# A change to a kernel

A Trainium2 kernel in Tile. Each change is traced through the code before it is run; then its result is given, and at the end why.

## The inputs

From the reference program:

~~~python
D_MODEL = 1024
BATCH = 1
SEQ = 512
DEPTH = 1
GRID_W = 64
CTX_LEN = 256
EPS = 1e-6
ROPE_THETA = 10000.0
Q_BLOCK = 128
DIFF_HEADS = 4
DIFF_HEAD_DIM = 64
DIFF_V_DIM = 2 * DIFF_HEAD_DIM
DIFF_WIDTH = DIFF_HEADS * DIFF_V_DIM
DIFF_SCALE = DIFF_HEAD_DIM ** -0.5
MLA_HEADS = 4
MLA_NOPE = 128
MLA_ROPE = 64
MLA_V = 128
MLA_Q_RANK = 256
MLA_KV_RANK = 128
MLA_WIDTH = MLA_HEADS * MLA_V
MLA_SCALE = (MLA_NOPE + MLA_ROPE) ** -0.5
MIX_WIDTH = DIFF_WIDTH + MLA_WIDTH
ROPE_PAIRS = DIFF_HEAD_DIM // 4
IN_SPLITS = (DIFF_HEADS * 2 * DIFF_HEAD_DIM,
             DIFF_HEADS * 2 * DIFF_HEAD_DIM,
             DIFF_HEADS * DIFF_V_DIM,
             MLA_Q_RANK,
             MLA_KV_RANK,
             MLA_ROPE)
IN_COLS = sum(IN_SPLITS)
N_EXPERTS = 32
TOP_K = 4
D_FF = 1024
SWIGLU_LIMIT = 7.0
SWIGLU_ALPHA = 1.702
MOE_BLOCK = 128
kernel_name = "hybrid_diffattn_mla_moe_dit_layer"
~~~

The reference program's inputs, by name, type and shape:

~~~text
x: float32 [1, 512, 1024]
c: float32 [1, 1024]
ctx: float32 [1, 256, 1024]
c_ctx: float32 [1024]
w_ada: float32 [1, 1024, 6144]
b_ada: float32 [1, 6144]
attn_norm_w: float32 [1, 1024]
w_in: float32 [1, 1024, 1984]
q_norm_w: float32 [1, 256]
kv_norm_w: float32 [1, 128]
w_uq: float32 [1, 256, 768]
w_ukv: float32 [1, 128, 1024]
lambda_q1: float32 [1, 64]
lambda_k1: float32 [1, 64]
lambda_q2: float32 [1, 64]
lambda_k2: float32 [1, 64]
subln_w: float32 [1, 128]
w_out: float32 [1, 1024, 1024]
ffn_norm_w: float32 [1, 1024]
router_w: float32 [1, 1024, 32]
router_b: float32 [1, 32]
w1: float32 [1, 32, 1024, 2048]
b1: float32 [1, 32, 2048]
w2: float32 [1, 32, 1024, 1024]
b2: float32 [1, 32, 1024]
final_norm_w: float32 [1024]
~~~

## The kernel

This version passes the check below. Parts that the changes do not touch are left out, as marked.

~~~python
from contextlib import ExitStack
import concourse.bass as bass
from concourse import mybir
F32 = mybir.dt.float32
F32R = mybir.dt.float32r
BF = mybir.dt.bfloat16
I32 = mybir.dt.int32
U32 = mybir.dt.uint32
AF = mybir.ActivationFunctionType
OP = mybir.AluOpType
AX = mybir.AxisListType
PSUM = bass.MemoryType.PSUM
DRAM = bass.MemoryType.DRAM
P = 128
NT = 4
NCT = 2
KT = 8
D = 1024
H = 4
NE = 32
NKT = NT + NCT
KEYS = NKT * P
EPS = 1e-6
LAM_INIT = 0.2
DIFF_SCALE = 64.0 ** -0.5
MLA_SCALE = 192.0 ** -0.5
LIMIT = 7.0
ALPHA = 1.702
NO_RANK = 65536.0
CAP = 128
RING_A, RING_B = 4, 7
PQ = 5
C_ID, C_IOTA, C_TRI, C_EXP, C_TOK, C_DUMP, C_PMOD, C_P, C_COS, C_SIN = 0, 128, 256, 384, 416, 420, 421, 422, 424, 552
C_COLS = 680
PROBE = None
def body(ctx, tc, x, ctxt, cc, w_ada, b_acol, b_arow, anw, w_d, w_m, qnw, kvw, w_uq, w_ukv, lams, subln, w_out,
         ffn_w, router_w, router_b, w1, b1, w2, b2, fin_w, cst, out):
    nc = tc.nc
    V, S, G, T, SP = nc.vector, nc.scalar, nc.gpsimd, nc.tensor, nc.sync
    def probe(name, ap):
        if PROBE is not None:
            PROBE(nc, name, ap)
    def bcast_row(ap, n):
        return bass.AP(tensor=ap.tensor, offset=ap.offset, ap=[[0, P], [1, n]])
    const = ctx.enter_context(tc.tile_pool(name="const", bufs=1))
    small = ctx.enter_context(tc.tile_pool(name="small", bufs=3))
    dram = ctx.enter_context(tc.tile_pool(name="dram", bufs=1, space=DRAM))
    hf_d = dram.tile([NT * P, D], F32, name="hf_d")
    acc_d = dram.tile([NT * P + P, D], F32, name="acc_d")
    def rsqrt(ss, n, scale):
        m = small.tile([P, n], F32, name="rs_m")
        V.tensor_scalar(m, ss, scale, EPS, op0=OP.mult, op1=OP.add)
        i = small.tile([P, n], I32, name="rs_i")
        V.tensor_scalar(i, m.bitcast(I32), 1, None, op0=OP.logical_shift_right)
        y = small.tile([P, n], F32, name="rs_y")
        V.tensor_scalar(y.bitcast(I32), i, -1.0, 1597463040.0, op0=OP.mult, op1=OP.add)
        t = small.tile([P, n], F32, name="rs_t")
        for _ in range(3):
            V.tensor_tensor(t, y, y, op=OP.mult)
            V.scalar_tensor_tensor(t, t, -0.5, m, op0=OP.mult, op1=OP.mult)
            V.scalar_tensor_tensor(y, t, 1.5, y, op0=OP.add, op1=OP.mult)
        return y
    def split(src, hi, lo, sub=None):
        S.copy(hi, src)
        (sub or V).tensor_tensor(lo, src, hi.bitcast(F32), op=OP.subtract)
    def mm3(o, lh, ll, rh, rl, start, stop):
        T.matmul(o, lh, rh, start=start, stop=False)
        T.matmul(o, lh, rl, start=False, stop=False)
        T.matmul(o, ll, rh, start=False, stop=stop)
    ccs = const.tile([P, KT, 2], F32, name="ccs")
    SP.dma_start(ccs, cc)
    K = const.tile([P, C_COLS], F32, name="K")
    SP.dma_start(K, cst)
    ident = K[:, C_ID:C_ID + P]
# ... lines 75 to 79 left out
    ones = const.tile([P, P], F32, name="ones")
    V.memset(ones, 1.0)
    cols = const.tile([P, 16 + KT + 2 + 1 + 1], F32, name="cols")
# ... lines 83 to 88 left out
    lamt = const.tile([P, 4, 64], F32, name="lamt")
    SP.dma_start(lamt.rearrange("p a b -> p (a b)"), bcast_row(lams, 256))
    nlam = const.tile([P, 1], F32, name="nlam")
    pro = ExitStack()
    ps = pro.enter_context(tc.tile_pool(name="ps", bufs=2, space=PSUM))
    def mix_tiles(name):
        m = pro.enter_context(tc.tile_pool(name=name, bufs=1, side="right"))
        return ([m.tile([P, NT * P], F32R, name=f"{name}h{i}") for i in range(H)],
                [m.tile([P, NT * P], F32R, name=f"{name}l{i}") for i in range(H)])
    mixh, mixl = mix_tiles("mixd")
    prj = ExitStack()
    pj = prj.enter_context(tc.tile_pool(name="pj", bufs=1, side="right"))
    hTh = [pj.tile([P, KEYS], F32R, name=f"hTh{k}") for k in range(KT)]
    hTl = [pj.tile([P, KEYS], F32R, name=f"hTl{k}") for k in range(KT)]
    st = ExitStack()
    sp_ = st.enter_context(tc.tile_pool(name="start", bufs=1))
    xt = sp_.tile([P, NKT, D], F32, name="xt")
# ... lines 106 to 109 left out
    for j in range(4):
        w = sp_.tile([P, KT, 512], F32, name="wa", bufs=2)
        SP.dma_start(w, w_ada[j])
        wa1.append(w)
    sil = const.tile([P, KT, 2], F32, name="sil")
    S.activation(sil, ccs, AF.Exp, scale=-1.0)
    V.tensor_scalar(sil, sil, 1.0, None, op0=OP.add)
    V.reciprocal(sil, sil)
    V.tensor_tensor(sil, sil, ccs, op=OP.mult)
    lsum = small.tile([P, 2], F32, name="lsum")
    ljunk = small.tile([P, 64], F32, name="ljunk")
# ... lines 121 to 123 left out
    lexp = small.tile([P, 2], F32, name="lexp")
# ... lines 125 to 127 left out
    sub8 = const.tile([P, 1], F32, name="sub8")
    V.tensor_scalar(sub8, subc, 1.0 - LAM_INIT, None, op0=OP.mult)
    ss = small.tile([P, NKT], F32, name="ss")
    for t in range(NKT):
        junk = sp_.tile([P, D], F32, name="junk", bufs=2)
# ... lines 133 to 136 left out
    pa = ps.tile([P, 16, 2], F32, name="pj")
# ... lines 138 to 142 left out
    mod = const.tile([P, 16, 2], F32, name="mod")
    V.tensor_tensor(mod, pa, bcol[:, :, None].to_broadcast([P, 16, 2]), op=OP.add)
    gsc = const.tile([P, KT, 2], F32, name="gsc")
    V.tensor_scalar(gsc, mod[:, 8:16, :], 1.0, None, op0=OP.add)
    V.tensor_tensor(gsc, gsc, anwc[:, :, None].to_broadcast([P, KT, 2]), op=OP.mult)
    for k in range(KT):
        for which, t0, n in ((0, 0, NT), (1, NT, NCT)):
            pt = ps.tile([P, 512], F32, name="tr")
            for t in range(n):
                T.transpose(pt[:, t * P:(t + 1) * P], xt[:, t0 + t, k * P:(k + 1) * P], ident)
            hv = sp_.tile([P, 512], F32, name="hv", bufs=3)
# ... lines 154 to 163 left out
    att = atx.enter_context(tc.tile_pool(name="att", bufs=1))
    def load_chunk(src, n):
        wh, wl = [], []
        for g in range(4):
            raw = pj.tile([P, 2, n], F32, name="craw", bufs=2, padded_shape=[P, 2, 448])
            SP.dma_start(raw, src[:, 2 * g:2 * g + 2, :])
            for k in range(2):
                a = pj.tile([P, n], F32R, name="cwh", bufs=9)
                b = pj.tile([P, n], F32R, name="cwl", bufs=9)
                split(raw[:, k, :], a, b)
                wh.append(a)
                wl.append(b)
        return wh, wl
    def project(o, t, wh, wl, c0, c1):
        ts = slice(t * P, (t + 1) * P)
        for k in range(KT):
            mm3(o, hTh[k][:, ts], hTl[k][:, ts], wh[k][:, c0:c1], wl[k][:, c0:c1], k == 0, k == KT - 1)
    def rope(src, nb, t, dst):
        def bc(v):
            return v[:, None, :, :].to_broadcast([P, nb, 2, 16])
        v5 = src.rearrange("p (b a h i) -> p b a h i", b=nb, a=2, h=2)
        t1 = att.tile([P, nb * 64], F32, name="rope1", bufs=2, padded_shape=[P, 256])
        t2 = att.tile([P, nb * 64], F32, name="rope2", bufs=2, padded_shape=[P, 256])
        a5 = t1.rearrange("p (b a h i) -> p b a h i", b=nb, a=2, h=2)
        b5 = t2.rearrange("p (b a h i) -> p b a h i", b=nb, a=2, h=2)
        for h in range(2):
            V.tensor_tensor(a5[:, :, :, h, :], v5[:, :, :, h, :], bc(cosv[:, t]), op=OP.mult)
            V.tensor_tensor(b5[:, :, :, h, :], v5[:, :, :, 1 - h, :], bc(sinv[:, t]), op=OP.mult)
        d6 = dst.rearrange("p b r (a h i) -> p b r a h i", a=2, h=2)
        for r in range(2):
            G.tensor_tensor(d6[:, :, r, :, 0, :], a5[:, :, :, 0, :], b5[:, :, :, 0, :], op=OP.subtract)
            G.tensor_tensor(d6[:, :, r, :, 1, :], a5[:, :, :, 1, :], b5[:, :, :, 1, :], op=OP.add)
    def twice(src, nb, dst, eng):
        v = src.rearrange("p (b i) -> p b i", b=nb)
        eng(dst, v[:, :, None, :].to_broadcast([P, nb, 2, 64]))
    def flat(ap):
        return ap.rearrange("p r i -> p (r i)")
    def stack_q(srcs, c, name, pool=None):
        A = (pool or att).tile([P, NT * P], F32R, name=name, bufs=2)
        pt = ps.tile([P, 512], F32, name="tr")
        for t in range(NT):
            T.transpose(pt[:, t * P:(t + 1) * P], flat(srcs[t]), ident)
        S.copy(A, pt)
        lo = slice(64, 128) if c == 0 else slice(0, 64)
        V.tensor_tensor(A[lo, :], pt[lo, :], A[lo, :].bitcast(F32), op=OP.subtract)
        return A
    def stack_k(srcs, c, B, Cl):
        r = slice(0, 64) if c == 0 else slice(64, 128)
        for t0, n in ((0, NT), (NT, NCT)):
            pt = ps.tile([P, 512], F32, name="tr")
            for t in range(n):
                T.transpose(pt[:, t * P:(t + 1) * P], flat(srcs[t0 + t]), ident)
            d = slice(t0 * P, (t0 + n) * P)
            S.copy(B[:, d], pt[:, :n * P])
            V.tensor_tensor(Cl[r, d], pt[r, :n * P], B[r, d].bitcast(F32), op=OP.subtract)
    KCH = ((0, 512), (512, KEYS))
    def softmax(sc, scale, name, bufs):
        mx = small.tile([P, 2], F32, name="mx")
        V.tensor_reduce(mx[:, 0:1], sc, axis=AX.X, op=OP.max)
        V.tensor_scalar(mx[:, 1:2], mx[:, 0:1], -scale, None, op0=OP.mult)
        e = att.tile([P, KEYS], F32, name=name, bufs=bufs)
        su = small.tile([P, 2], F32, name="su")
        S.activation(e, sc, AF.Exp, scale=scale, bias=mx[:, 1:2], accum_out=su[:, 0:1])
        V.reciprocal(su[:, 1:2], su[:, 0:1])
        return e, su
    def attend(pq, vh, vl):
        o = ps.tile([P, 512], F32, name="pj")
        for kt in range(NKT):
            pt = ps.tile([P, 512], F32, name="tr")
            for t in range(NT):
                T.transpose(pt[:, t * P:(t + 1) * P], pq[t][:, kt * P:(kt + 1) * P], ident)
            a = att.tile([P, 512], F32R, name="pth", bufs=3)
            b = att.tile([P, 512], F32R, name="ptl", bufs=3)
            split(pt, a, b)
            mm3(o, vh(kt), vl(kt), a, b, kt == 0, kt == NKT - 1)
        return o
    def diff_project(h):
        wh, wl = load_chunk(w_d[h], 384)
        r = att.tile([P, NKT, 4, 2, 64], F32, name="dqk", bufs=1)
        vh = att.tile([P, NKT, P], F32R, name="dvh", bufs=2)
        vl = att.tile([P, NKT, P], F32R, name="dvl", bufs=2)
        for t in range(NT):
            o = ps.tile([P, 512], F32, name="pj")
            project(o[:, :384], t, wh, wl, 0, 384)
            rope(o[:, 0:256], 4, t, r[:, t, :])
            split(o[:, 256:384], vh[:, t, :], vl[:, t, :])
        for t in range(NT, NKT):
            o = ps.tile([P, 512], F32, name="pj")
            project(o[:, :256], t, wh, wl, 128, 384)
            twice(o[:, 0:128], 2, r[:, t, 2:4], S.copy)
            split(o[:, 128:256], vh[:, t, :], vl[:, t, :])
        A, B = [], []
        Cl = att.tile([P, KEYS], F32R, name="dkl", bufs=2)
        for c in range(2):
            A.append(stack_q([r[:, t, c] for t in range(NT)], c, f"dqs{c}"))
            b = att.tile([P, KEYS], F32R, name=f"dks{c}", bufs=2)
            stack_k([r[:, t, 2 + c] for t in range(NKT)], c, b, Cl)
            B.append(b)
        return A, B, Cl, vh, vl
    def diff_attend(h, A, B, Cl, vh, vl):
        pq = []
        for t in range(NT):
            q = slice(t * P, (t + 1) * P)
            es = []
            for c in range(2):
                sc = ps.tile([P, KEYS], F32, name="sc")
                r = slice(0, 64) if c == 0 else slice(64, 128)
                for a, b in KCH:
                    T.matmul(sc[:, a:b], A[c][:, q], B[c][:, a:b], start=True, stop=False)
                    T.matmul(sc[:, a:b], A[c][r, q], Cl[r, a:b], start=False, stop=True)
                es.append(softmax(sc, DIFF_SCALE, ("pq", "e1")[c], (PQ, 2)[c]))
            (e0, s0), (e1, s1) = es
            V.tensor_tensor(s1[:, 1:2], s1[:, 1:2], nlam, op=OP.mult)
            S.activation(e0, e0, AF.Copy, scale=s0[:, 1:2])
            V.scalar_tensor_tensor(e0, e1, s1[:, 1:2], e0, op0=OP.mult, op1=OP.add)
            pq.append(e0)
        o = attend(pq, lambda kt: vh[:, kt, :], lambda kt: vl[:, kt, :])
        of = att.tile([P, 512], F32, name="of", bufs=1)
        S.copy(of, o)
        sq = att.tile([P, 512], F32, name="e1", bufs=2, padded_shape=[P, KEYS])
        S.activation(sq, of, AF.Square)
        sp = ps.tile([P, 512], F32, name="tr")
        for t in range(NT):
            T.matmul(sp[:, t:t + 1], sq[:, t * P:(t + 1) * P], ones[:, 0:1], start=True, stop=True)
        y = rsqrt(sp[:, 0:NT], NT, 1.0 / P)
        bp = ps.tile([P, 512], F32, name="tr")
        for t in range(NT):
            T.matmul(bp[:, t * P:(t + 1) * P], y[:, t:t + 1].to_broadcast([P, P]), ident, start=True, stop=True)
        V.scalar_tensor_tensor(of, of, sub8, bp, op0=OP.mult, op1=OP.mult)
        split(of, mixh[h], mixl[h])
    for h in range(H):
        dp = diff_project(h)
        diff_attend(h, *dp)
    probe("mixh0", mixh[0].bitcast(F32))
    probe("mixl0", mixl[0].bitcast(F32))
    wh, wl = load_chunk(w_m, 448)
    lat = att.tile([P, NKT, 448], F32, name="dqk", bufs=1, padded_shape=[P, NKT, 512])
    krr = att.tile([P, NKT, 1, 2, 64], F32, name="pq", bufs=PQ)
    mss = small.tile([P, NKT, 2], F32, name="mss", bufs=1)
    V.memset(mss, 1.0)
    for t in range(NKT):
        o = ps.tile([P, 512], F32, name="pj")
        c0 = 0 if t < NT else 256
        project(o[:, c0:448], t, wh, wl, c0, 448)
        S.copy(lat[:, t, c0:448], o[:, c0:448])
        mj = att.tile([P, 256], F32, name="e1", bufs=2, padded_shape=[P, KEYS])
        if t < NT:
            S.activation(mj, lat[:, t, 0:256], AF.Square, scale=0.0625, accum_out=mss[:, t, 0:1])
            rope(lat[:, t, 384:448], 1, t, krr[:, t])
        else:
            twice(lat[:, t, 384:448], 1, krr[:, t], G.tensor_copy)
        mk = att.tile([P, P], F32, name="e1", bufs=2, padded_shape=[P, KEYS])
        S.activation(mk, lat[:, t, 256:384], AF.Square, scale=128.0 ** -0.5, accum_out=mss[:, t, 1:2])
    mr = rsqrt(mss.rearrange("p t c -> p (t c)"), NKT * 2, 1.0)
    for t in range(NKT):
        if t < NT:
            V.tensor_scalar(lat[:, t, 0:256], lat[:, t, 0:256], mr[:, 2 * t:2 * t + 1], None, op0=OP.mult)
        V.tensor_scalar(lat[:, t, 256:384], lat[:, t, 256:384], mr[:, 2 * t + 1:2 * t + 2], None, op0=OP.mult)
# ... lines 322 to 325 left out
    ml = mla.enter_context(tc.tile_pool(name="ml", bufs=1, side="right"))
    ad = mla.enter_context(tc.tile_pool(name="ad", bufs=1, side="right"))
    def latent_t(c0, t0, n, w, hi, lo):
        pt = ps.tile([P, 512], F32, name="tr")
        for t in range(n):
            T.transpose(pt[:, t * P:(t + 1) * P], lat[:, t0 + t, c0:c0 + P], ident)
        v = ml.tile([P, 512], F32, name="ltv", bufs=2)
        S.activation(v[:, :n * P], pt[:, :n * P], AF.Copy, scale=w)
        V.tensor_copy(hi, v[:, :n * P])
        V.tensor_tensor(lo, v[:, :n * P], hi.bitcast(F32), op=OP.subtract)
    cqh = ml.tile([P, 2, 512], F32R, name="cqh")
    cql = ml.tile([P, 2, 512], F32R, name="cql")
    for k in range(2):
        latent_t(k * P, 0, NT, qnwc[:, k:k + 1], cqh[:, k, :], cql[:, k, :])
    ckh = ml.tile([P, KEYS], F32R, name="ckh")
    ckl = ml.tile([P, KEYS], F32R, name="ckl")
    latent_t(256, 0, NT, kvwc, ckh[:, 0:512], ckl[:, 0:512])
    latent_t(256, NT, NCT, kvwc, ckh[:, 512:KEYS], ckl[:, 512:KEYS])
    uqh = ml.tile([P, 2, 768], F32R, name="uqh")
    uql = ml.tile([P, 2, 768], F32R, name="uql")
    ukh = ml.tile([P, D], F32R, name="ukh")
    ukl = ml.tile([P, D], F32R, name="ukl")
    for k in range(2):
        raw = ml.tile([P, 768], F32, name="uraw", bufs=2, padded_shape=[P, D])
        SP.dma_start(raw, w_uq[:, k, :])
        split(raw, uqh[:, k, :], uql[:, k, :])
    raw = ml.tile([P, D], F32, name="uraw", bufs=2, padded_shape=[P, D])
    SP.dma_start(raw, w_ukv)
    split(raw, ukh, ukl)
    qrn = ml.tile([P, NT, H, 2, 64], F32, name="qrn")
    for t in range(NT):
        o = ps.tile([P, 512], F32, name="pj")
# ... lines 358 to 360 left out
        rope(o[:, :256], 4, t, qrn[:, t])
    krh = att.tile([P, KEYS], F32R, name="dkl", bufs=2)
    krl = att.tile([P, KEYS], F32R, name="dkl", bufs=2)
    stack_k([krr[:, t, 0] for t in range(NKT)], 0, krh, krl)
    for h in range(H):
        hs = slice(h * P, (h + 1) * P)
        qh = att.tile([P, 512], F32R, name="dqs0", bufs=2)
        ql = att.tile([P, 512], F32R, name="dqs1", bufs=2)
        o = ps.tile([P, 512], F32, name="pj")
# ... lines 370 to 372 left out
        kh = att.tile([P, KEYS], F32R, name="dks0", bufs=2)
        kl = att.tile([P, KEYS], F32R, name="dks1", bufs=2)
        for a, b in KCH:
            o = ps.tile([P, 512], F32, name="pj")
            mm3(o[:, :b - a], ukh[:, hs], ukl[:, hs], ckh[:, a:b], ckl[:, a:b], True, True)
            split(o[:, :b - a], kh[:, a:b], kl[:, a:b])
        A = stack_q([qrn[:, t, h] for t in range(NT)], 0, "qrs", ml)
        mvh = att.tile([P, NKT, P], F32R, name="dvh", bufs=2)
        mvl = att.tile([P, NKT, P], F32R, name="dvl", bufs=2)
        vs = slice(512 + h * P, 512 + (h + 1) * P)
        for t in range(NKT):
            o = ps.tile([P, 512], F32, name="pj")
# ... lines 385 to 387 left out
        pq = []
        for t in range(NT):
            q = slice(t * P, (t + 1) * P)
            sc = ps.tile([P, KEYS], F32, name="sc")
# ... lines 392 to 398 left out
        o = attend(pq, lambda kt: mvh[:, kt, :], lambda kt: mvl[:, kt, :])
        split(o, mixh[H + h], mixl[H + h])
    probe("mixh4", mixh[4].bitcast(F32))
    ada_d = dram.tile([8, 512], F32, name="ada_d")
    for j in range(8):
        ac = ad.tile([P, 512], F32, name="ac", bufs=2)
        for k in range(KT):
            w = ad.tile([P, 512], F32, name="wa2", bufs=3)
# ... lines 407 to 412 left out
        o = ps.tile([P, 512], F32, name="pj")
        T.matmul(o[0:1, :], ones[:, 0:1], ac, start=True, stop=True)
        br = ad.tile([1, 512], F32, name="br", bufs=1)
# ... lines 416 to 420 left out
    def ada_row(dst, i):
        SP.dma_start(dst, bass.AP(tensor=ada_d.tensor, offset=ada_d.offset + i * D, ap=[[0, P], [1, D]]))
    mst = ctx.enter_context(tc.tile_pool(name="mst", bufs=1))
    gf = mst.tile([P, D], F32, name="gf")
    bsp = mst.tile([96, 3 * D], BF, name="bsp")
    sel = mst.tile([96, NE], BF, name="sel")
    wra = ctx.enter_context(tc.tile_pool(name="wra", bufs=RING_A))
    fin = ExitStack()
    fp = fin.enter_context(tc.tile_pool(name="fp", bufs=1, side="right"))
    fq = fin.enter_context(tc.tile_pool(name="fq", bufs=1, side="right"))
    woh, wol = [], []
    for k in range(KT):
        raw = fp.tile([P, D], F32, name="woraw", bufs=2)
        SP.dma_start(raw, w_out[k * P:(k + 1) * P, :])
        a = fp.tile([P, D], F32R, name=f"woh{k}")
        b = fp.tile([P, D], F32R, name=f"wol{k}")
# ... lines 437 to 439 left out
    rw = fq.tile([P, KT, NE], F32, name="rw")
    SP.dma_start(rw, router_w)
    rb = fq.tile([P, NE], F32, name="rb")
    SP.dma_start(rb, bcast_row(router_b, NE))
    ga = fq.tile([P, D], F32, name="ga")
    sf = fq.tile([P, D], F32, name="sf")
    gfw = fq.tile([P, D], F32, name="gfw")
    ffr = fq.tile([P, D], F32, name="fj", bufs=1)
# ... lines 448 to 452 left out
    V.scalar_tensor_tensor(gfw, gfw, 1.0, ffr, op0=OP.add, op1=OP.mult)
    V.tensor_scalar(sel, iota_e[0:96, :], K[0:96, C_PMOD:C_PMOD + 1], None, op0=OP.is_equal)
    for j in range(6):
        js = slice(j * 512, (j + 1) * 512)
        braw = fq.tile([96, 512], F32, name="braw")
        bh = fq.tile([96, 512], BF, name="bh")
# ... lines 459 to 469 left out
    L = const.tile([P, NT, NE], F32, name="L")
    zt = fq.tile([P, D], F32, name="fj", bufs=1)
    V.memset(zt, 0.0)
    SP.dma_start(acc_d[NT * P:(NT + 1) * P, :], zt)
    for t in range(NT):
        q = slice(t * P, (t + 1) * P)
        x1 = fq.tile([P, D], F32, name="x1", bufs=2)
        xr = fq.tile([P, D], F32, name="xr", bufs=2)
        SP.dma_start(xr, x[q, :])
        for n in range(2):
            ns = slice(n * 512, (n + 1) * 512)
            o = ps.tile([P, 512], F32, name="pj")
# ... lines 482 to 486 left out
        fj = fq.tile([P, D], F32, name="fj", bufs=1)
        fs = small.tile([P, 1], F32, name="fs")
        S.activation(fj, x1, AF.Square, accum_out=fs)
        y = rsqrt(fs, 1, 1.0 / D)
        hf = fq.tile([P, D], F32, name="hf", bufs=2)
        V.scalar_tensor_tensor(hf, x1, y, gfw, op0=OP.mult, op1=OP.mult)
        V.tensor_tensor(hf, hf, sf, op=OP.add)
        SP.dma_start(hf_d[q, :], hf)
        hT = fq.tile([P, KT, P], F32, name="hT", bufs=1)
        for g in range(2):
            pt = ps.tile([P, 512], F32, name="tr")
# ... lines 498 to 500 left out
        lo = ps.tile([P, 512], F32, name="pj")
# ... lines 502 to 504 left out
    mx8 = fq.tile([P, NT, 8], F32, name="mx8")
    ix8 = fq.tile([P, NT, 8], U32, name="ix8")
# ... lines 507 to 509 left out
    ixf = fq.tile([P, NT, 4], F32, name="ixf")
    V.tensor_copy(ixf, ix8[:, :, 0:4])
    gt = fq.tile([P, NT, 4], F32, name="gt")
    V.tensor_tensor(gt, mx8[:, :, 0:4], mx8[:, :, 0:1].to_broadcast([P, NT, 4]), op=OP.subtract)
    S.activation(gt, gt, AF.Exp)
    gs = fq.tile([P, NT], F32, name="gs")
    V.tensor_reduce(gs, gt, axis=AX.X, op=OP.add)
    V.reciprocal(gs, gs)
    V.tensor_tensor(gt, gt, gs[:, :, None].to_broadcast([P, NT, 4]), op=OP.mult)
    Gt = fq.tile([P, NT, NE], F32, name="Gt")
    Mk = const.tile([P, NT, NE], F32, name="Mk")
    oh = fq.tile([P, NT, NE], F32, name="oh")
    og = fq.tile([P, NT, NE], F32, name="og")
# ... lines 523 to 527 left out
        V.tensor_tensor(Mk, Mk, oh, op=OP.add)
        V.tensor_tensor(og, oh, gt[:, :, k:k + 1].to_broadcast([P, NT, NE]), op=OP.mult)
        V.tensor_tensor(Gt, Gt, og, op=OP.add)
    rp = ps.tile([P, 512], F32, name="tr")
# ... lines 532 to 539 left out
    R = const.tile([P, NT, NE], F32, name="R")
    V.tensor_scalar(R, Mk, -NO_RANK, NO_RANK, op0=OP.mult, op1=OP.add)
    V.tensor_tensor(R, R, rp[:, 0:NT * NE].rearrange("p (t e) -> p t e", t=NT), op=OP.add)
    cnt = const.tile([P, NE], F32, name="cnt")
    V.tensor_copy(cnt, cp)
    tokg = const.tile([P, NT, NE, 3], F32, name="tokg")
# ... lines 546 to 553 left out
    wrb = ctx.enter_context(tc.tile_pool(name="wrb", bufs=RING_B))
    wc = ctx.enter_context(tc.tile_pool(name="wc", bufs=4, side="right"))
    mo = ctx.enter_context(tc.tile_pool(name="mo", bufs=2, side="right"))
    mps = ctx.enter_context(tc.tile_pool(name="mps", bufs=1, space=PSUM))
    turn = [0]
    def raw_tile():
        i = turn[0] % (RING_A + RING_B)
        turn[0] += 1
        return (wra if i < RING_A else wrb).tile([P, 2 * D], F32, name="raw")
    xgs = [mo.tile([P, D], F32, name=f"xg{i}", bufs=1) for i in range(3)]
    for g_ in xgs:
        V.memset(g_, 0.0)
    def slots(onehot, rhs):
        sp = mps.tile([P, 512], F32, name="tr", bufs=2)
        for t in range(NT):
            T.matmul(sp[:, 0:3], onehot[:, t, :], rhs(t), start=(t == 0), stop=(t == NT - 1))
        sv = mo.tile([P, 3], F32, name="sv", bufs=5)
        V.tensor_copy(sv, sp[:, 0:3])
        si = mo.tile([P, 1], I32, name="si", bufs=5)
        inv = mo.tile([P, 1], F32, name="inv", bufs=3)
        dump = K[:, C_DUMP:C_DUMP + 1]
        V.tensor_scalar(inv, sv[:, 1:2], -1.0, 1.0, op0=OP.mult, op1=OP.add)
        V.scalar_tensor_tensor(si, inv, dump, sv[:, 0:1], op0=OP.mult, op1=OP.add)
        return si, sv
    def gather(xg, si):
        G.indirect_dma_start(xg, None, hf_d[:], bass.IndirectOffsetOnAxis(ap=si[:, :1], axis=0),
                             bounds_check=NT * P - 1, oob_is_err=False)
    def transposed(src, hi, lo):
        for g in range(2):
            pt = mps.tile([P, 512], F32, name="tr", bufs=2)
            for k in range(4):
                T.transpose(pt[:, k * P:(k + 1) * P], src(4 * g + k), ident)
            d = slice(4 * g, 4 * g + 4)
            split(pt, hi[:, d, :].rearrange("p k t -> p (k t)"), lo[:, d, :].rearrange("p k t -> p (k t)"))
    def swiglu(bank):
        act = mo.tile([P, D], F32, name="act", bufs=1)
        for n in range(2):
            ns = slice(n * 512, (n + 1) * 512)
            g_ = mo.tile([P, 512], F32, name="g", bufs=2)
            V.tensor_scalar(g_, bank[n], LIMIT, None, op0=OP.min)
            sg = mo.tile([P, 512], F32, name="sg", bufs=2)
            S.activation(sg, g_, AF.Sigmoid, scale=ALPHA)
            u_ = mo.tile([P, 512], F32, name="u", bufs=2)
# ... lines 597 to 600 left out
    def finish(banks, si, gate):
        ys = mo.tile([P, D], F32, name="ys", bufs=2)
        for n in range(2):
            ns = slice(n * 512, (n + 1) * 512)
            V.scalar_tensor_tensor(ys[:, ns], banks[n], gate, gf[:, ns], op0=OP.mult, op1=OP.mult)
        G.indirect_dma_start(acc_d[:], bass.IndirectOffsetOnAxis(ap=si[:, :1], axis=0), ys, None,
                             bounds_check=NT * P + P - 1, oob_is_err=True, compute_op=OP.add)
    def weight_halves(raw):
        for c in range(2):
            cs = slice(c * D, (c + 1) * D)
            a = wc.tile([P, D], F32R, name="wh")
            b = wc.tile([P, D], F32R, name="wl")
            split(raw[:, cs], a, b)
            yield c, a, b
    def bias(o, lhsT, c0):
        T.matmul(o, lhsT, bsp[:, c0:c0 + 512], start=True, stop=False)
    class Expert:
        pass
    def prep(e):
        s = Expert()
        s.e = e
        onehot = mo.tile([P, NT, P], F32, name="onehot", bufs=1)
        for t in range(NT):
            G.tensor_scalar(onehot[:, t, :], iota, R[:, t, e:e + 1], None, op0=OP.is_equal)
        s.si, s.sv = slots(onehot, lambda t: tokg[:, t, e, :])
        s.xg = xgs[e % 3]
        gather(s.xg, s.si)
        return s
    def front(s):
        e, xg = s.e, s.xg
        xh = mo.tile([P, KT, P], F32R, name="xh")
        xl = mo.tile([P, KT, P], F32R, name="xl")
        transposed(lambda k: xg[:, k * P:(k + 1) * P], xh, xl)
        s.bank = [mps.tile([P, 512], F32, name=f"g1_{i}") for i in range(4)]
        lt = sel[:, e:e + 1].to_broadcast([96, P])
# ... lines 636 to 646 left out
    def back(s):
        e = s.e
        ah = mo.tile([P, KT, P], F32R, name="ah", bufs=1)
        al = mo.tile([P, KT, P], F32R, name="al", bufs=1)
        transposed(lambda k: s.act[:, k * P:(k + 1) * P], ah, al)
        lt = sel[:, e:e + 1].to_broadcast([96, P])
        bank = [mps.tile([P, 512], F32, name=f"g2_{i}") for i in range(2)]
# ... lines 654 to 674 left out
    nb = const.tile([P, NE], F32, name="nb")
    more = const.tile([P, NE], F32, name="more")
    V.tensor_scalar(nb, cnt, float(CAP), None, op0=OP.is_gt)
    for b in range(2, NT * P // CAP):
        V.tensor_scalar(more, cnt, float(b * CAP), None, op0=OP.is_gt)
        V.tensor_tensor(nb, nb, more, op=OP.add)
    off = const.tile([P, NE], F32, name="off")
# ... lines 682 to 684 left out
    end = const.tile([P, NE], F32, name="end")
    V.tensor_tensor(end, off, nb, op=OP.add)
    total = const.tile([P, 1], I32, name="total")
    V.tensor_copy(total, end[:, NE - 1:NE])
    it = const.tile([P, 1], F32, name="it")
# ... lines 690 to 693 left out
    with tc.For_i(0, n_extra) as _:
        z = mo.tile([P, 3, NE], F32, name="z", bufs=1)
        zc = mo.tile([P, 4], F32, name="zc", bufs=1)
# ... lines 697 to 705 left out
        zr = mo.tile([P, NT, NE], F32, name="zr", bufs=1)
        rk = mo.tile([P, NT], F32, name="rk", bufs=1)
        tg = mo.tile([P, NT, 3], F32, name="tg", bufs=1)
        zb = z[:, 0:1, :].to_broadcast([P, NT, NE])
        V.tensor_tensor(zr, R, zb, op=OP.mult)
        V.tensor_reduce(rk, zr, axis=AX.X, op=OP.add)
# ... lines 712 to 716 left out
        onehot = mo.tile([P, NT, P], F32, name="onehot", bufs=1)
# ... lines 718 to 721 left out
        xT = mo.tile([P, KT, P], F32, name="ys", bufs=2)
        def plain_t(src, dst):
            for g in range(2):
                pt = mps.tile([P, 512], F32, name="tr", bufs=2)
                for k in range(4):
                    T.transpose(pt[:, k * P:(k + 1) * P], src(4 * g + k), ident)
                V.tensor_copy(dst[:, 4 * g:4 * g + 4, :].rearrange("p k t -> p (k t)"), pt)
        plain_t(lambda k: xgs[0][:, k * P:(k + 1) * P], xT)
        ls = mo.tile([96, P], BF, name="ls", bufs=1)
        V.tensor_tensor(ls, K[0:96, C_PMOD:C_PMOD + 1].to_broadcast([96, P]),
                        zc[0:96, 0:1].to_broadcast([96, P]), op=OP.is_equal)
        row = mo.tile([P, 1], F32, name="row", bufs=1)
        V.scalar_tensor_tensor(row, zc[:, 0:1], float(D), K[:, C_P:C_P + 1], op0=OP.mult, op1=OP.add)
        def rows(src, k, raw):
            ri = mo.tile([P, 1], I32, name="ri", bufs=2)
            V.tensor_scalar(ri, row, float(k * P), None, op0=OP.add)
            G.indirect_dma_start(raw, None, src, bass.IndirectOffsetOnAxis(ap=ri[:, :1], axis=0),
                                 bounds_check=NE * D - 1, oob_is_err=True)
        banks = [mps.tile([P, 512], F32, name=f"g1_{i}") for i in range(4)]
# ... lines 741 to 749 left out
        banks = [mps.tile([P, 512], F32, name=f"g2_{i}") for i in range(2)]
# ... lines 751 to 758 left out
        V.tensor_scalar(it, it, 1.0, None, op0=OP.add)
    fr = mo.tile([P, D], F32, name="onehot", bufs=1)
    SP.dma_start(fr, bcast_row(fin_w, D))
    for t in range(NT):
        q = slice(t * P, (t + 1) * P)
        a = mo.tile([P, D], F32, name="xh")
        SP.dma_start(a, acc_d[q, :])
        j = mo.tile([P, D], F32, name="xl")
        fs = small.tile([P, 1], F32, name="fs")
        S.activation(j, a, AF.Square, accum_out=fs)
        y = rsqrt(fs, 1, 1.0 / D)
        V.scalar_tensor_tensor(j, a, y, fr, op0=OP.mult, op1=OP.mult)
        SP.dma_start(out[q, :], j)
def kernel(x, c, ctx, c_ctx, w_ada, b_ada, attn_norm_w, w_in, q_norm_w, kv_norm_w, w_uq, w_ukv, lambda_q1, lambda_k1,
# ... lines 773 to 777 left out
    def arr(a):
        return np.ascontiguousarray(np.asarray(a))
    def col(a, n):
        return arr(np.asarray(a).reshape(n, P).T)
    (x, c, ctx, c_ctx, w_ada, b_ada, attn_norm_w, w_in, q_norm_w, kv_norm_w, w_uq, w_ukv, subln_w, w_out, ffn_norm_w,
# ... lines 783 to 802 left out
    wi = w_in[0].reshape(KT, P, 1984).transpose(1, 0, 2)
    w_d = np.stack([np.concatenate([wi[:, :, s * 512 + h * P:s * 512 + (h + 1) * P] for s in range(3)], axis=2)
                    for h in range(H)])
# ... lines 806 to 809 left out
    feeds = {
# ... lines 811 to 814 left out
        "anw": col(attn_norm_w, KT), "w_d": w_d, "w_m": wi[:, :, 1536:], "qnw": col(q_norm_w, 2),
# ... lines 816 to 823 left out
    for name, a in feeds.items():
        a = arr(a)
        arrays["in_" + name] = a
        args[name] = nc.dram_tensor("in_" + name, a.shape, mybir.dt.from_np(a.dtype), kind="ExternalInput").ap()
    args["out"] = nc.dram_tensor("out_x", (NT * P, D), F32, kind="ExternalOutput").ap()
# ... lines 829 to 834 left out
~~~

## The check

Each version is built for the chip and then run in the instruction-level simulator with its race detector on. The run must end, and the outputs must be finite and agree with the reference within bounds. A version can fail by a data race, a semaphore race, a deadlock, NaN or inf, wrong values, a read of memory that it has not written, or a refusal by the build. The simulator fills memory that was never written with NaN and refuses most reads of bytes that still belong to an earlier tile. Tile gives a tile its slot at its first write; tiles of one tag take their slots in the order in which the code first writes them, while other ready work may be reordered; a deadlock over slots is found when the kernel is built. The race detector takes semaphore waits and drains, with what follows from them, as order. Queue order serves between TensorE's matmuls and transposes, except in the row-tile case below; on another engine it does not order a compute instruction's write after an earlier compute instruction's read, whatever the distance. It also counts as data races, when nothing orders them, two engines on one PSUM bank and 32-partition quadrant, reads included; two matmuls from different row tiles of one tiling mode into one bank and quadrant; and two Pool instructions in which different Q7 cores both read or both write the same 16 partitions, the cores being counted from each operand's start partition. A wait on an engine's compute instruction covers its earlier compute instructions. Most reads of SBUF or PSUM bytes last written under another tensor's name are refused, padding included.

## Change 1, to the kernel above

~~~diff
--- before.py
+++ after.py
@@ -29,11 +29,15 @@
 NO_RANK = 65536.0
 CAP = 128
 RING_A, RING_B = 4, 7
-PQ = 5
+PQ = 4
+CW = 15
+TRB = 1
+PJB = 2
+ROT = 9
 C_ID, C_IOTA, C_TRI, C_EXP, C_TOK, C_DUMP, C_PMOD, C_P, C_COS, C_SIN = 0, 128, 256, 384, 416, 420, 421, 422, 424, 552
 C_COLS = 680
 PROBE = None
-def body(ctx, tc, x, ctxt, cc, w_ada, b_acol, b_arow, anw, w_d, w_m, qnw, kvw, w_uq, w_ukv, lams, subln, w_out,
+def body(ctx, tc, x, ctxt, cc, w_ada, b_acol, b_arow, anw, w_qk, w_v, w_m, qnw, kvw, w_uq, w_ukv, lams, subln, w_out,
          ffn_w, router_w, router_b, w1, b1, w2, b2, fin_w, cst, out):
     nc = tc.nc
     V, S, G, T, SP = nc.vector, nc.scalar, nc.gpsimd, nc.tensor, nc.sync
@@ -134,7 +138,7 @@
     rstd = rsqrt(ss, NKT, 1.0 / D)
     for t in range(NKT):
         V.tensor_scalar(xt[:, t, :], xt[:, t, :], rstd[:, t:t + 1], None, op0=OP.mult)
-    pa = ps.tile([P, 16, 2], F32, name="pj")
+    pa = ps.tile([P, 16, 2], F32, name="pj", bufs=PJB)
     for j in range(4):
         for c in range(4):
             for k in range(KT):
@@ -147,7 +151,7 @@
     V.tensor_tensor(gsc, gsc, anwc[:, :, None].to_broadcast([P, KT, 2]), op=OP.mult)
     for k in range(KT):
         for which, t0, n in ((0, 0, NT), (1, NT, NCT)):
-            pt = ps.tile([P, 512], F32, name="tr")
+            pt = ps.tile([P, 512], F32, name="tr", bufs=TRB)
             for t in range(n):
                 T.transpose(pt[:, t * P:(t + 1) * P], xt[:, t0 + t, k * P:(k + 1) * P], ident)
             hv = sp_.tile([P, 512], F32, name="hv", bufs=3)
@@ -165,11 +169,11 @@
     def load_chunk(src, n):
         wh, wl = [], []
         for g in range(4):
-            raw = pj.tile([P, 2, n], F32, name="craw", bufs=2, padded_shape=[P, 2, 448])
+            raw = pj.tile([P, 2, n], F32, name="craw", bufs=3, padded_shape=[P, 2, 256])
             SP.dma_start(raw, src[:, 2 * g:2 * g + 2, :])
             for k in range(2):
-                a = pj.tile([P, n], F32R, name="cwh", bufs=9)
-                b = pj.tile([P, n], F32R, name="cwl", bufs=9)
+                a = pj.tile([P, n], F32R, name="cwh", bufs=CW, padded_shape=[P, 256])
+                b = pj.tile([P, n], F32R, name="cwl", bufs=CW, padded_shape=[P, 256])
                 split(raw[:, k, :], a, b)
                 wh.append(a)
                 wl.append(b)
@@ -200,7 +204,7 @@
         return ap.rearrange("p r i -> p (r i)")
     def stack_q(srcs, c, name, pool=None):
         A = (pool or att).tile([P, NT * P], F32R, name=name, bufs=2)
-        pt = ps.tile([P, 512], F32, name="tr")
+        pt = ps.tile([P, 512], F32, name="tr", bufs=TRB)
         for t in range(NT):
             T.transpose(pt[:, t * P:(t + 1) * P], flat(srcs[t]), ident)
         S.copy(A, pt)
@@ -210,7 +214,7 @@
     def stack_k(srcs, c, B, Cl):
         r = slice(0, 64) if c == 0 else slice(64, 128)
         for t0, n in ((0, NT), (NT, NCT)):
-            pt = ps.tile([P, 512], F32, name="tr")
+            pt = ps.tile([P, 512], F32, name="tr", bufs=TRB)
             for t in range(n):
                 T.transpose(pt[:, t * P:(t + 1) * P], flat(srcs[t0 + t]), ident)
             d = slice(t0 * P, (t0 + n) * P)
@@ -227,39 +231,49 @@
         V.reciprocal(su[:, 1:2], su[:, 0:1])
         return e, su
     def attend(pq, vh, vl):
-        o = ps.tile([P, 512], F32, name="pj")
-        for kt in range(NKT):
-            pt = ps.tile([P, 512], F32, name="tr")
-            for t in range(NT):
-                T.transpose(pt[:, t * P:(t + 1) * P], pq[t][:, kt * P:(kt + 1) * P], ident)
-            a = att.tile([P, 512], F32R, name="pth", bufs=3)
-            b = att.tile([P, 512], F32R, name="ptl", bufs=3)
-            split(pt, a, b)
-            mm3(o, vh(kt), vl(kt), a, b, kt == 0, kt == NKT - 1)
+        o = ps.tile([P, 512], F32, name="oo", bufs=1)
+        for g in range(2):
+            gs = slice(g * 256, (g + 1) * 256)
+            for kt in range(NKT):
+                pt = ps.tile([P, 512], F32, name="tr", bufs=TRB)
+                for t in range(2):
+                    T.transpose(pt[:, t * P:(t + 1) * P], pq[2 * g + t][:, kt * P:(kt + 1) * P], ident)
+                a = att.tile([P, 256], F32R, name="pth", bufs=4)
+                b = att.tile([P, 256], F32R, name="ptl", bufs=4)
+                split(pt[:, 0:256], a, b)
+                mm3(o[:, gs], vh[:, kt, :], vl[:, kt, :], a, b, kt == 0, kt == NKT - 1)
         return o
-    def diff_project(h):
-        wh, wl = load_chunk(w_d[h], 384)
-        r = att.tile([P, NKT, 4, 2, 64], F32, name="dqk", bufs=1)
-        vh = att.tile([P, NKT, P], F32R, name="dvh", bufs=2)
-        vl = att.tile([P, NKT, P], F32R, name="dvl", bufs=2)
-        for t in range(NT):
-            o = ps.tile([P, 512], F32, name="pj")
-            project(o[:, :384], t, wh, wl, 0, 384)
-            rope(o[:, 0:256], 4, t, r[:, t, :])
-            split(o[:, 256:384], vh[:, t, :], vl[:, t, :])
-        for t in range(NT, NKT):
-            o = ps.tile([P, 512], F32, name="pj")
-            project(o[:, :256], t, wh, wl, 128, 384)
-            twice(o[:, 0:128], 2, r[:, t, 2:4], S.copy)
-            split(o[:, 128:256], vh[:, t, :], vl[:, t, :])
+    def diff_qk(h):
+        wh, wl = load_chunk(w_qk[h], 256)
+        r = []
+        for t in range(NKT):
+            rt = att.tile([P, 4, 2, 64], F32, name="rot", bufs=ROT)
+            r.append(rt)
+            o = ps.tile([P, 512], F32, name="pj", bufs=PJB)
+            if t < NT:
+                project(o[:, :256], t, wh, wl, 0, 256)
+                rope(o[:, 0:256], 4, t, rt)
+            else:
+                project(o[:, :P], t, wh, wl, 128, 256)
+                twice(o[:, 0:P], 2, rt[:, 2:4], S.copy)
         A, B = [], []
         Cl = att.tile([P, KEYS], F32R, name="dkl", bufs=2)
         for c in range(2):
-            A.append(stack_q([r[:, t, c] for t in range(NT)], c, f"dqs{c}"))
+            A.append(stack_q([r[t][:, c] for t in range(NT)], c, f"dqs{c}"))
             b = att.tile([P, KEYS], F32R, name=f"dks{c}", bufs=2)
-            stack_k([r[:, t, 2 + c] for t in range(NKT)], c, b, Cl)
+            stack_k([r[t][:, 2 + c] for t in range(NKT)], c, b, Cl)
             B.append(b)
-        return A, B, Cl, vh, vl
+        return A, B, Cl
+    def diff_v(j):
+        wh, wl = load_chunk(w_v[j], 256)
+        vh = [att.tile([P, NKT, P], F32R, name="dvh", bufs=3) for _ in range(2)]
+        vl = [att.tile([P, NKT, P], F32R, name="dvl", bufs=3) for _ in range(2)]
+        for t in range(NKT):
+            o = ps.tile([P, 512], F32, name="pj", bufs=PJB)
+            project(o[:, :256], t, wh, wl, 0, 256)
+            for i in range(2):
+                split(o[:, i * P:(i + 1) * P], vh[i][:, t, :], vl[i][:, t, :])
+        return vh, vl
     def diff_attend(h, A, B, Cl, vh, vl):
         pq = []
         for t in range(NT):
@@ -277,48 +291,65 @@
             S.activation(e0, e0, AF.Copy, scale=s0[:, 1:2])
             V.scalar_tensor_tensor(e0, e1, s1[:, 1:2], e0, op0=OP.mult, op1=OP.add)
             pq.append(e0)
-        o = attend(pq, lambda kt: vh[:, kt, :], lambda kt: vl[:, kt, :])
+        o = attend(pq, vh, vl)
         of = att.tile([P, 512], F32, name="of", bufs=1)
         S.copy(of, o)
         sq = att.tile([P, 512], F32, name="e1", bufs=2, padded_shape=[P, KEYS])
         S.activation(sq, of, AF.Square)
-        sp = ps.tile([P, 512], F32, name="tr")
+        sp = ps.tile([P, 512], F32, name="tr", bufs=TRB)
         for t in range(NT):
             T.matmul(sp[:, t:t + 1], sq[:, t * P:(t + 1) * P], ones[:, 0:1], start=True, stop=True)
         y = rsqrt(sp[:, 0:NT], NT, 1.0 / P)
-        bp = ps.tile([P, 512], F32, name="tr")
+        bp = ps.tile([P, 512], F32, name="tr", bufs=TRB)
         for t in range(NT):
             T.matmul(bp[:, t * P:(t + 1) * P], y[:, t:t + 1].to_broadcast([P, P]), ident, start=True, stop=True)
         V.scalar_tensor_tensor(of, of, sub8, bp, op0=OP.mult, op1=OP.mult)
         split(of, mixh[h], mixl[h])
+    lat = [None] * NKT
+    krr = []
+    mss = small.tile([P, NKT, 2], F32, name="mss", bufs=1)
+    def latents():
+        wq = load_chunk(w_m[:, :, 0:256], 256)
+        kr = att.tile([P, NKT, 1, 2, 64], F32, name="krr", bufs=1)
+        V.memset(mss, 1.0)
+        for t in range(NKT):
+            lt = lat[t] = att.tile([P, 448], F32, name="rot", bufs=ROT, padded_shape=[P, 512])
+            if t < NT:
+                o = ps.tile([P, 512], F32, name="pj", bufs=PJB)
+                project(o[:, :256], t, *wq, 0, 256)
+                S.copy(lt[:, 0:256], o[:, 0:256])
+                mj = att.tile([P, 256], F32, name="e1", bufs=2, padded_shape=[P, KEYS])
+                S.activation(mj, lt[:, 0:256], AF.Square, scale=0.0625, accum_out=mss[:, t, 0:1])
+        wk = load_chunk(w_m[:, :, 256:448], 192)
+        for t in range(NKT):
+            lt = lat[t]
+            o = ps.tile([P, 512], F32, name="pj", bufs=PJB)
+            project(o[:, :192], t, *wk, 0, 192)
+            S.copy(lt[:, 256:448], o[:, 0:192])
+            if t < NT:
+                rope(lt[:, 384:448], 1, t, kr[:, t])
+            else:
+                twice(lt[:, 384:448], 1, kr[:, t], G.tensor_copy)
+            krr.append(kr[:, t, 0])
+            mk = att.tile([P, P], F32, name="e1", bufs=2, padded_shape=[P, KEYS])
+            S.activation(mk, lt[:, 256:384], AF.Square, scale=128.0 ** -0.5, accum_out=mss[:, t, 1:2])
+    qk = {0: diff_qk(0)}
+    vv = diff_v(0)
     for h in range(H):
-        dp = diff_project(h)
-        diff_attend(h, *dp)
+        diff_attend(h, *qk.pop(h), vv[0][h % 2], vv[1][h % 2])
+        if h + 1 < H:
+            qk[h + 1] = diff_qk(h + 1)
+        if h == 1:
+            vv = diff_v(1)
+        if h == 2:
+            latents()
     probe("mixh0", mixh[0].bitcast(F32))
     probe("mixl0", mixl[0].bitcast(F32))
-    wh, wl = load_chunk(w_m, 448)
-    lat = att.tile([P, NKT, 448], F32, name="dqk", bufs=1, padded_shape=[P, NKT, 512])
-    krr = att.tile([P, NKT, 1, 2, 64], F32, name="pq", bufs=PQ)
-    mss = small.tile([P, NKT, 2], F32, name="mss", bufs=1)
-    V.memset(mss, 1.0)
-    for t in range(NKT):
-        o = ps.tile([P, 512], F32, name="pj")
-        c0 = 0 if t < NT else 256
-        project(o[:, c0:448], t, wh, wl, c0, 448)
-        S.copy(lat[:, t, c0:448], o[:, c0:448])
-        mj = att.tile([P, 256], F32, name="e1", bufs=2, padded_shape=[P, KEYS])
-        if t < NT:
-            S.activation(mj, lat[:, t, 0:256], AF.Square, scale=0.0625, accum_out=mss[:, t, 0:1])
-            rope(lat[:, t, 384:448], 1, t, krr[:, t])
-        else:
-            twice(lat[:, t, 384:448], 1, krr[:, t], G.tensor_copy)
-        mk = att.tile([P, P], F32, name="e1", bufs=2, padded_shape=[P, KEYS])
-        S.activation(mk, lat[:, t, 256:384], AF.Square, scale=128.0 ** -0.5, accum_out=mss[:, t, 1:2])
     mr = rsqrt(mss.rearrange("p t c -> p (t c)"), NKT * 2, 1.0)
     for t in range(NKT):
         if t < NT:
-            V.tensor_scalar(lat[:, t, 0:256], lat[:, t, 0:256], mr[:, 2 * t:2 * t + 1], None, op0=OP.mult)
-        V.tensor_scalar(lat[:, t, 256:384], lat[:, t, 256:384], mr[:, 2 * t + 1:2 * t + 2], None, op0=OP.mult)
+            V.tensor_scalar(lat[t][:, 0:256], lat[t][:, 0:256], mr[:, 2 * t:2 * t + 1], None, op0=OP.mult)
+        V.tensor_scalar(lat[t][:, 256:384], lat[t][:, 256:384], mr[:, 2 * t + 1:2 * t + 2], None, op0=OP.mult)
     prj.close()
     mh_, ml_ = mix_tiles("mixm")
     mixh, mixl = mixh + mh_, mixl + ml_
@@ -326,9 +357,9 @@
     ml = mla.enter_context(tc.tile_pool(name="ml", bufs=1, side="right"))
     ad = mla.enter_context(tc.tile_pool(name="ad", bufs=1, side="right"))
     def latent_t(c0, t0, n, w, hi, lo):
-        pt = ps.tile([P, 512], F32, name="tr")
+        pt = ps.tile([P, 512], F32, name="tr", bufs=TRB)
         for t in range(n):
-            T.transpose(pt[:, t * P:(t + 1) * P], lat[:, t0 + t, c0:c0 + P], ident)
+            T.transpose(pt[:, t * P:(t + 1) * P], lat[t0 + t][:, c0:c0 + P], ident)
         v = ml.tile([P, 512], F32, name="ltv", bufs=2)
         S.activation(v[:, :n * P], pt[:, :n * P], AF.Copy, scale=w)
         V.tensor_copy(hi, v[:, :n * P])
@@ -346,42 +377,43 @@
     ukh = ml.tile([P, D], F32R, name="ukh")
     ukl = ml.tile([P, D], F32R, name="ukl")
     for k in range(2):
-        raw = ml.tile([P, 768], F32, name="uraw", bufs=2, padded_shape=[P, D])
+        raw = ml.tile([P, 768], F32, name="uraw", bufs=1, padded_shape=[P, D])
         SP.dma_start(raw, w_uq[:, k, :])
         split(raw, uqh[:, k, :], uql[:, k, :])
-    raw = ml.tile([P, D], F32, name="uraw", bufs=2, padded_shape=[P, D])
+    raw = ml.tile([P, D], F32, name="uraw", bufs=1, padded_shape=[P, D])
     SP.dma_start(raw, w_ukv)
     split(raw, ukh, ukl)
-    qrn = ml.tile([P, NT, H, 2, 64], F32, name="qrn")
+    qrn = []
     for t in range(NT):
-        o = ps.tile([P, 512], F32, name="pj")
+        qrn.append(att.tile([P, H, 2, 64], F32, name="rot", bufs=ROT))
+        o = ps.tile([P, 512], F32, name="pj", bufs=PJB)
         for k in range(2):
             q = slice(t * P, (t + 1) * P)
             mm3(o[:, :256], cqh[:, k, q], cql[:, k, q], uqh[:, k, 512:768], uql[:, k, 512:768], k == 0, k == 1)
-        rope(o[:, :256], 4, t, qrn[:, t])
+        rope(o[:, :256], 4, t, qrn[t])
     krh = att.tile([P, KEYS], F32R, name="dkl", bufs=2)
     krl = att.tile([P, KEYS], F32R, name="dkl", bufs=2)
-    stack_k([krr[:, t, 0] for t in range(NKT)], 0, krh, krl)
+    stack_k(krr, 0, krh, krl)
     for h in range(H):
         hs = slice(h * P, (h + 1) * P)
         qh = att.tile([P, 512], F32R, name="dqs0", bufs=2)
         ql = att.tile([P, 512], F32R, name="dqs1", bufs=2)
-        o = ps.tile([P, 512], F32, name="pj")
+        o = ps.tile([P, 512], F32, name="pj", bufs=PJB)
         for k in range(2):
             mm3(o, uqh[:, k, hs], uql[:, k, hs], cqh[:, k, :], cql[:, k, :], k == 0, k == 1)
         split(o, qh, ql)
         kh = att.tile([P, KEYS], F32R, name="dks0", bufs=2)
         kl = att.tile([P, KEYS], F32R, name="dks1", bufs=2)
         for a, b in KCH:
-            o = ps.tile([P, 512], F32, name="pj")
+            o = ps.tile([P, 512], F32, name="pj", bufs=PJB)
             mm3(o[:, :b - a], ukh[:, hs], ukl[:, hs], ckh[:, a:b], ckl[:, a:b], True, True)
             split(o[:, :b - a], kh[:, a:b], kl[:, a:b])
-        A = stack_q([qrn[:, t, h] for t in range(NT)], 0, "qrs", ml)
-        mvh = att.tile([P, NKT, P], F32R, name="dvh", bufs=2)
-        mvl = att.tile([P, NKT, P], F32R, name="dvl", bufs=2)
+        A = stack_q([qrn[t][:, h] for t in range(NT)], 0, "qrs", ml)
+        mvh = att.tile([P, NKT, P], F32R, name="dvh", bufs=3)
+        mvl = att.tile([P, NKT, P], F32R, name="dvl", bufs=3)
         vs = slice(512 + h * P, 512 + (h + 1) * P)
         for t in range(NKT):
-            o = ps.tile([P, 512], F32, name="pj")
+            o = ps.tile([P, 512], F32, name="pj", bufs=PJB)
             ts = slice(t * P, (t + 1) * P)
             mm3(o[:, :P], ckh[:, ts], ckl[:, ts], ukh[:, vs], ukl[:, vs], True, True)
             split(o[:, :P], mvh[:, t, :], mvl[:, t, :])
@@ -396,7 +428,7 @@
             e, su = softmax(sc, MLA_SCALE, "pq", PQ)
             S.activation(e, e, AF.Copy, scale=su[:, 1:2])
             pq.append(e)
-        o = attend(pq, lambda kt: mvh[:, kt, :], lambda kt: mvl[:, kt, :])
+        o = attend(pq, mvh, mvl)
         split(o, mixh[H + h], mixl[H + h])
     probe("mixh4", mixh[4].bitcast(F32))
     ada_d = dram.tile([8, 512], F32, name="ada_d")
@@ -410,7 +442,7 @@
             else:
                 S.activation(w, w, AF.Copy, scale=sil[:, k, 0:1])
                 G.tensor_tensor(ac, ac, w, op=OP.add)
-        o = ps.tile([P, 512], F32, name="pj")
+        o = ps.tile([P, 512], F32, name="pj", bufs=PJB)
         T.matmul(o[0:1, :], ones[:, 0:1], ac, start=True, stop=True)
         br = ad.tile([1, 512], F32, name="br", bufs=1)
         SP.dma_start(br, b_arow[j * 512:(j + 1) * 512].rearrange("(o n) -> o n", o=1))
@@ -430,7 +462,7 @@
     fq = fin.enter_context(tc.tile_pool(name="fq", bufs=1, side="right"))
     woh, wol = [], []
     for k in range(KT):
-        raw = fp.tile([P, D], F32, name="woraw", bufs=2)
+        raw = fp.tile([P, D], F32, name="woraw", bufs=1)
         SP.dma_start(raw, w_out[k * P:(k + 1) * P, :])
         a = fp.tile([P, D], F32R, name=f"woh{k}")
         b = fp.tile([P, D], F32R, name=f"wol{k}")
@@ -478,7 +510,7 @@
         SP.dma_start(xr, x[q, :])
         for n in range(2):
             ns = slice(n * 512, (n + 1) * 512)
-            o = ps.tile([P, 512], F32, name="pj")
+            o = ps.tile([P, 512], F32, name="pj", bufs=PJB)
             for k in range(KT):
                 mm3(o, mixh[k][:, q], mixl[k][:, q], woh[k][:, ns], wol[k][:, ns], k == 0, k == KT - 1)
             V.tensor_tensor(x1[:, ns], o, ga[:, ns], op=OP.mult)
@@ -494,11 +526,11 @@
         SP.dma_start(hf_d[q, :], hf)
         hT = fq.tile([P, KT, P], F32, name="hT", bufs=1)
         for g in range(2):
-            pt = ps.tile([P, 512], F32, name="tr")
+            pt = ps.tile([P, 512], F32, name="tr", bufs=TRB)
             for k in range(4):
                 T.transpose(pt[:, k * P:(k + 1) * P], hf[:, (4 * g + k) * P:(4 * g + k + 1) * P], ident)
             S.copy(hT[:, 4 * g:4 * g + 4, :].rearrange("p k t -> p (k t)"), pt)
-        lo = ps.tile([P, 512], F32, name="pj")
+        lo = ps.tile([P, 512], F32, name="pj", bufs=PJB)
         for k in range(KT):
             T.matmul(lo[:, :NE], hT[:, k, :], rw[:, k, :], start=(k == 0), stop=(k == KT - 1))
         V.tensor_tensor(L[:, t, :], lo[:, :NE], rb, op=OP.add)
@@ -528,7 +560,7 @@
         V.tensor_tensor(Mk, Mk, oh, op=OP.add)
         V.tensor_tensor(og, oh, gt[:, :, k:k + 1].to_broadcast([P, NT, NE]), op=OP.mult)
         V.tensor_tensor(Gt, Gt, og, op=OP.add)
-    rp = ps.tile([P, 512], F32, name="tr")
+    rp = ps.tile([P, 512], F32, name="tr", bufs=TRB)
     for t in range(NT):
         rs = rp[:, t * NE:(t + 1) * NE]
         for u in range(t):
@@ -801,8 +833,9 @@
     k[:, C_COS:C_COS + P] = np.cos(angt)
     k[:, C_SIN:C_SIN + P] = np.sin(angt)
     wi = w_in[0].reshape(KT, P, 1984).transpose(1, 0, 2)
-    w_d = np.stack([np.concatenate([wi[:, :, s * 512 + h * P:s * 512 + (h + 1) * P] for s in range(3)], axis=2)
-                    for h in range(H)])
+    w_qk = np.stack([np.concatenate([wi[:, :, s * 512 + h * P:s * 512 + (h + 1) * P] for s in range(2)], axis=2)
+                     for h in range(H)])
+    w_v = np.stack([wi[:, :, 1024 + j * 256:1024 + (j + 1) * 256] for j in range(2)])
     uq = w_uq[0].reshape(2, P, H, 192).transpose(1, 0, 2, 3)
     uq = np.concatenate([uq[..., :128].reshape(P, 2, 512), uq[..., 128:].reshape(P, 2, 256)], axis=2)
     ukv = w_ukv[0].reshape(P, H, 256)
@@ -812,7 +845,7 @@
         "cc": np.stack([c[0], c_ctx]).reshape(2, KT, P).transpose(2, 1, 0),
         "w_ada": w_ada[0].reshape(KT, P, 12, 512).transpose(2, 1, 0, 3),
         "b_acol": col(b_ada[0][:2048], 16), "b_arow": b_ada[0][2048:],
-        "anw": col(attn_norm_w, KT), "w_d": w_d, "w_m": wi[:, :, 1536:], "qnw": col(q_norm_w, 2),
+        "anw": col(attn_norm_w, KT), "w_qk": w_qk, "w_v": w_v, "w_m": wi[:, :, 1536:], "qnw": col(q_norm_w, 2),
         "kvw": col(kv_norm_w, 1), "w_uq": uq, "w_ukv": ukv,
         "lams": np.concatenate([np.asarray(v).reshape(-1) for v in (lambda_q1, lambda_k1, lambda_q2, lambda_k2)]),
         "subln": col(subln_w, 1), "w_out": w_out[0], "ffn_w": ffn_norm_w[0],
~~~

### Trace

1. The hunks in order.
   - Constants: PQ 5→4; new CW=15, TRB=1, PJB=2, ROT=9. `w_d` becomes `w_qk`, `w_v`.
   - PSUM: every `pj` tile gets bufs 2, every `tr` tile of pool `ps` bufs 1; `attend` gets tag `oo`, bufs 1.
   - `load_chunk`: `craw` 3 × [2,256], `cwh`/`cwl` 15 × 256 columns.
   - `attend`: two 256-column groups, `pth`/`ptl` 4 × 256.
   - `diff_project` splits into `diff_qk` (tag `rot`, one tile per token tile) and `diff_v` (two heads, `dvh`/`dvl` bufs 3).
   - `latents()` runs after `diff_qk(3)`, before head 3's attention; `lat` is six `rot` tiles, `krr` has its own tag.
   - MLA: `uraw` bufs 1, `qrn` four `rot` tiles, `mvh`/`mvl` bufs 3. `woraw` bufs 1. Host: `w_qk`, `w_v` arrays.

2. PSUM banks. `sc` is 768 fp32 = 3072 B, two banks, times 2 = 4. `pj` 2, `tr` 1, `oo` 1. The sum is 8 of 8. The old sum was 4+2+2 = 8. Each printed `tr`, `pj` and `oo` call of the prologue carries one count per tag. It fits.

3. Can one `tr` slot lock up? Places with two `tr` tiles close together: in `diff_attend`, `sp` then `bp`. `bp` is first written by a matmul reading `y`, which comes from `rsqrt(sp[:, 0:NT], ...)`. Only its first instruction reads `sp`, so `sp` is released before `bp` is needed. In `stack_q`, `pt` is read by `S.copy` and the V subtract, then freed. In `attend` each `pt` is consumed by `split`, which needs only `pth`/`ptl` slots freed by earlier matmuls into `oo`. No cycle arises.

4. Do the two groups in the one `oo` bank damage each other? Group 0 covers columns 0:256 and runs start at kt=0, stop at kt=5. Group 1 covers 256:512 and starts afterwards with its own `start`. The Trainium skill (PSUM page) says `first_mm` clears the bits of the whole 2 KiB bank on the quadrants written, not data. Group 0 must therefore have no accumulating matmul left. Could the scheduler lift the first matmul of (g1, kt0) above the last ones of (g0, kt5)? It needs `a` from its `pt`, and that `pt` needs the single `tr` slot, free only after `split` of (g0, kt5) wrote both `a` and `b`. So all inputs of group 0's last three matmuls are ready first, and they stand earlier in priority. Group 0's sums keep their data when its bits are cleared, and nothing adds to them again. The values hold.

5. `oo` with one buffer: head h+1 writes it after `S.copy(of, o)` or `split(o, ...)` of head h, both before it in the code. It closes.

6. `rot`, 9 slots, in first-write order. qk(0): six, slots 0-5. qk(1): three free slots, then three of qk(0), released after `stack_k` of c=1. That needs `dqs`, `dks`, `dkl` slots, two each: head 0 takes one, head 1 the other, and head 2's stacks follow attention of head 0. Middle trip qk(3): tiles of qk(1), qk(2) are finished with. `latents`: `lat[0..3]` are first written in loop one, `lat[4]`, `lat[5]` in loop two, still in tag order; they wait at most on qk(3)'s tiles, whose stacks precede. Last: six `lat` live plus four `qrn` is 10 against 9. Is that a deadlock? All `lat` readers are the `latent_t` calls, which stand before the `qrn` loop and need only `ltv`, `cqh` and the like. The fourth `qrn` waits for a `lat` that is released without it. It closes.

7. `cwh`/`cwl`, 15 slots and chunks of 8: chunk 2 gets 7 free, its eighth waits for k=0 of chunk 1, released by that chunk's last `project`. In `latents`, `wq`'s projections are written before `wk` is loaded. It closes.

8. `dvh`: `diff_v(0)` takes two slots, `diff_v(1)` the third and head 0's, free after attention of head 0. It is called after head 1 was attended. First writes go i=0 then i=1, the order of the comprehension. MLA tiles take freed slots in turn. `pq`: four per head; the next head's first waits for group 0's transposes, which stand earlier.

9. Unwritten bytes. For t=4,5 only `rt[:, 2:4]` is written; `stack_q` reads t<4 only and `stack_k` reads 2+c. `lat[4]`, `lat[5]` columns 0:256 are neither scaled (`if t < NT`) nor transposed (`latent_t(256, NT, ...)`). `mss` columns for t≥4, c=0 come from `V.memset(mss, 1.0)`, before the `accum_out` writes. `kr[:, t]` is filled for all six t before `stack_k(krr, ...)`.

10. Indices. `w_v[j]` is columns 1024+256j, heads 2j and 2j+1; `vv[0][h % 2]` picks the right one, and `diff_v(1)` arrives before h=2. `wk` holds columns 256:448, so `lt[:, 256:448]` gets `o[:, 0:192]`. Shapes: `r[t][:, c]` is [P,2,64], as `flat` wants; `rt` is [P,4,2,64] for `rope`. `G.tensor_copy` reads `lt` in SBUF, legal for GpSimd. The feed names match the parameters of `body`.

11. SBUF in the diff phase, per partition. `att`: rope 4096, rot 18432, dvh+dvl 18432, dqs 8192, dks 12288, dkl 6144, pq 12288, e1 6144, pth+ptl 8192, of 2048, krr 3072 = 99328 (was 91136). `pj`: 49152+6144+30720 = 86016 (was 88576). `mixd` 16384. Sum 201728. Printed `const` tiles padded to 32 B: 8544; `small`: 2176. Total 212448 against about 212,800, so about 400 B remain. Left-out lines may hold further small tiles, so this closes only on the printed lines. The MLA phase shrinks `ml` by 12288, more than `att` grew.

12. Engine order. The sequences moved use ordinary tiles with tracked reads and writes, so Tile adds the waits. The new Pool writes to `kr` use the same 128 partitions, each core its own 16. `sc` keeps its parity of row tiles per slot.

13. Weighing: no race, lock or wrong index was found. The riskiest new access is group 1's `start` in the `oo` bank, closed by `kt == 0` coming after group 0's end in the code. The remaining risk is the SBUF total with about 400 B of slack. The forecast is a pass.

Verdict before the run: it passes the check (chance of passing: 77 in 100).

### Result

The version passed the check.

## Why change 1 passed

A near version deadlocked:

~~~text
DeadlockException: Deadlock detected!
Tile cwh_2870 (needed by I-2872, InstTensorCopy from kernel.py::68) is waiting for a slot of tag 'cwh' (without tag= or offset=, a tile's tag is its name) of pool 'pj' (bufs=15); all of that tag's slots are held by cwh_2796, cwh_2800, cwh_2806, cwh_2810, cwh_2816, cwh_2820, cwh_2826, cwh_2830, cwh_2836, cwh_2840, cwh_2846, cwh_2850, cwh_2856, cwh_2860, cwh_2866.
Tile pj_3011 (needed by I-3012, InstMatmult from kernel.py::71) is waiting for a slot of tag 'pj' (without tag= or offset=, a tile's tag is its name) of pool 'ps' (bufs=2); all of that tag's slots are held by pj_2905, pj_2972.
[cut]
~~~

From that version to this one:

~~~diff
--- before.py
+++ after.py
@@ -311,5 +311,4 @@
     def latents():
         wq = load_chunk(w_m[:, :, 0:256], 256)
-        wk = load_chunk(w_m[:, :, 256:448], 192)
         kr = att.tile([P, NKT, 1, 2, 64], F32, name="krr", bufs=1)
         V.memset(mss, 1.0)
@@ -322,4 +321,7 @@
                 mj = att.tile([P, 256], F32, name="e1", bufs=2, padded_shape=[P, KEYS])
                 S.activation(mj, lt[:, 0:256], AF.Square, scale=0.0625, accum_out=mss[:, t, 0:1])
+        wk = load_chunk(w_m[:, :, 256:448], 192)
+        for t in range(NKT):
+            lt = lat[t]
             o = ps.tile([P, 512], F32, name="pj", bufs=PJB)
             project(o[:, :192], t, *wk, 0, 192)
~~~

The easiest place to break is the weight ring in `latents`. `load_chunk` makes 8 `cwh` and 8 `cwl` tiles, and `CW = 15`, so two chunks need 16 slots of a tag and have 15. The eighth tile of the second chunk must wait for the first chunk's tile 0, which is free only after the last `project(o[:, :256], t, *wq, 0, 256)`, at t=3.

The passing version writes all four `wq` projections before `wk = load_chunk(...)`, so that wait ends.

The near version loaded `wk` first and ran both projections in one loop. Its message shows `cwh_2870` waiting with 15 named holders, `cwh_2796` to `cwh_2866`: likely all 8 of `wq` and 7 of `wk`. The t=0 projection on `wk` cannot finish without `wk`'s tile 7. The `wq` projection at t=3 needs a `pj` slot, and slots are handed out in first-write order. Two `pj` slots are held and `pj_3011` waits, so `wq`'s tile 0 is never released. Which projection each `pj` id belongs to is likely, not named.

The deciding rule comes from the message and the stated slot behaviour: a slot frees only after its tile's last use, and a tag's tiles are served in first-write order. Tile found the cycle while building, so nothing of the near version reached a chip.

The trace in hindsight. The forecast was right. Step 7 decided it: 7 free slots, the eighth waiting for tile 0 of the earlier chunk, and `wq` projected before `wk` is loaded. Step 13 ranked the `oo` bank as riskiest instead.

Step 6 is false in "All `lat` readers are the `latent_t` calls": `AF.Square`, `rope`, `twice` and `V.tensor_scalar` read them too. All stand before the `qrn` loop, so its finding holds.

Step 4 is unproven in "all inputs of group 0's last three matmuls are ready first": it covers `a` and `b` but leaves out `vh[:, kt, :]` and `vl[:, kt, :]`. The pass does not settle this.

Step 11 recounts to 212448 bytes with about 400 spare; it counted the printed lines only, and the build settles that the space suffices.

To carry over. When two weight chunks share a ring smaller than their sum, check that every use of the first is written before the second is loaded, and that no use of the first queues for a PSUM slot behind a use of the second.
